# A change to a kernel

A Trainium2 kernel in Tile. Each change is traced through the code before it is run; then its result is given, and at the end why.

## The inputs

From the reference program:

~~~python
D_MODEL = 1024
BATCH = 1
SEQ = 256
DEPTH = 1
N_HEADS = 8
HEAD_DIM = 64
ATTN_WIDTH = N_HEADS * HEAD_DIM
MOBA_BLOCK = 256
MOBA_TOPK = 3
Q_CHUNK = 64
ROPE_THETA = 500000.0
ROT_DIM = HEAD_DIM // 4
CONV_GROUPS = 8
CONV_WIDTH = 512
CONV_K = 3
D_FF = 2816
FFN_CONV_K = 3
GATE_WIDTH = 2 * D_MODEL
IN_WIDTH = 3 * ATTN_WIDTH + 3 * CONV_WIDTH + GATE_WIDTH
DEEPNORM_ALPHA = (2.0 * DEPTH) ** 0.25
DEEPNORM_BETA = (8.0 * DEPTH) ** -0.25
LN_EPS = 1e-5
kernel_name = "hybrid_moba_shortconv_convffn_deepnorm"
_drawn_inputs = setup_inputs
def setup_inputs(seed: int = 0) -> dict:
    key = jax.random.key(seed)
    ks = jax.random.split(key, 16)
    f32 = jnp.float32
    nrm = lambda k, shape, s: jax.random.normal(k, shape, f32) * s
    return {
        "x": jax.random.normal(ks[0], (BATCH, SEQ, D_MODEL), f32),
        "positions": jnp.broadcast_to(jnp.arange(SEQ, dtype=jnp.int32), (BATCH, SEQ)),
        "w_in": nrm(ks[1], (DEPTH, D_MODEL, IN_WIDTH), D_MODEL ** -0.5),
        "b_gate": nrm(ks[2], (DEPTH, GATE_WIDTH), 0.1),
        "w_attn_out": nrm(ks[3], (DEPTH, ATTN_WIDTH, D_MODEL), ATTN_WIDTH ** -0.5),
        "conv_w_mix": nrm(ks[4], (DEPTH, CONV_K, CONV_WIDTH), CONV_K ** -0.5),
        "w_conv_out": nrm(ks[5], (DEPTH, CONV_WIDTH, D_MODEL), CONV_WIDTH ** -0.5),
        "w_o": nrm(ks[6], (DEPTH, D_MODEL, D_MODEL), DEEPNORM_BETA * D_MODEL ** -0.5),
        "ln1_g": 1.0 + nrm(ks[7], (DEPTH, D_MODEL), 0.02),
        "ln1_b": nrm(ks[8], (DEPTH, D_MODEL), 0.02),
        "w_up": nrm(ks[9], (DEPTH, D_MODEL, 2 * D_FF), D_MODEL ** -0.5),
        "conv_w_ffn": nrm(ks[10], (DEPTH, FFN_CONV_K, 2 * D_FF), FFN_CONV_K ** -0.5),
        "w_down": nrm(ks[11], (DEPTH, D_FF, D_MODEL), DEEPNORM_BETA * D_FF ** -0.5),
        "ln2_g": 1.0 + nrm(ks[12], (DEPTH, D_MODEL), 0.02),
        "ln2_b": nrm(ks[13], (DEPTH, D_MODEL), 0.02),
    }
def setup_inputs(seed=0):
    import zlib
    import numpy as np
    out = dict(_drawn_inputs(seed))
    spreads = {}
    factors = {'b_gate': 5.188, 'ln1_g': 2.749, 'ln1_b': 2.867, 'ln2_g': 2.891, 'ln2_b': 2.747}
    for name, (base, spread) in spreads.items():
        noise = np.random.default_rng([zlib.crc32(name.encode()), seed]).standard_normal(out[name].shape)
        drawn = base * np.exp(spread * noise) if base else spread * noise
        out[name] = __import__('jax').numpy.asarray(drawn.astype(out[name].dtype))
    for name, factor in factors.items():
        out[name] = (out[name] * factor).astype(out[name].dtype)
    return out
~~~

## The kernel

This version passes the check below. Parts that the changes do not touch are left out, as marked.

~~~python
import math
from contextlib import ExitStack
import concourse.bass as bass
import concourse.tile as tile
from concourse import mybir
from concourse._compat import with_exitstack
F32 = mybir.dt.float32
F32R = mybir.dt.float32r
BF16 = mybir.dt.bfloat16
I32 = mybir.dt.int32
U16 = mybir.dt.uint16
AF = mybir.ActivationFunctionType
ALU = mybir.AluOpType
P = 128
S = 256
D = 1024
KT = D // P
H = 8
HD = 64
AW = 512
CW = 512
DFF = 2816
NP = DFF // P
ALPHA = 2.0 ** 0.25
EPS = 1e-5
SCALE = 1.0 / math.sqrt(HD)
NEG = -1e30
INV_FREQ = [1.0, 0.1939227432012558, 0.03760603070259094, 0.007292664609849453,
            0.0014142135623842478, 0.00027424818836152554, 5.318295734468848e-05,
            1.0313385246263351e-05]
TWO_PI = 6.283185307179586
PI_LO = 3.1415925
MAGIC = 12582912.0
def two_pi_parts(n, bits):
    parts, rest = [], TWO_PI
    for _ in range(n):
        e = math.floor(math.log2(rest))
        q = 2.0 ** (e - bits + 1)
        c = math.floor(rest / q) * q
        parts.append(c)
        rest -= c
    parts.append(rest)
    return parts
CHUNK = 2048
PIECES = {0: (0, 256, 768, 1280, 1792), 1: (0, 768, 1792), **{c: (0, 1024, 2048) for c in range(36, 41)}}
OFF_B, OFF_C, OFF_H, OFF_G = 3 * AW, 3 * AW + CW, 3 * AW + 2 * CW, 3 * AW + 3 * CW
TAIL = 8
LAST = 4
DOWNS = {3: 2, 4: 1, 5: 2, 6: 2, 7: 1, 8: 2, 9: 2, 10: 2}
def ffn_order():
    out, d = [], 0
    for c in range(NP // 2):
        out.extend(("up", c, v) for v in range(4))
        for _ in range(DOWNS.get(c, 0)):
            out.append(("dn", d, 0))
            d += 1
    out.extend(("dn", i, 0) for i in range(d, NP))
    assert d == NP - TAIL
    return out
def plan():
    chunks, units, first = [], [], {}
    def chunk(*us):
        c, off = len(chunks), 0
        chunks.append([])
        for k, n, blocks in us:
            chunks[c].append(len(units))
            units.append((c, off, k, n, blocks))
            off += k * n
        assert off <= CHUNK
    def mark(name):
        first[name] = len(units)
    def rows(w, k):
        chunk(*[(1, D, [(w, k + u, k + u + 1, 0, D)]) for u in range(2)])
    mark("qkv")
    for k in range(KT):
        chunk((1, S, [("xT", k, k + 1, 0, S)]),
              (2, 512, [("w_in", k, k + 1, 0, 1024)]),
              (1, 512, [("w_in", k, k + 1, 1024, 1536)]))
    for off in (OFF_H, OFF_C, OFF_B):
        mark(off)
        for half in range(2):
            chunk(*[(2, 512, [("w_in", k, k + 1, off, off + 512) for k in (4 * half + 2 * u, 4 * half + 2 * u + 1)])
                    for u in range(2)])
    for nb in range(4):
        mark(("g", nb))
        for half in range(2):
            chunk(*[(2, 512, [("w_in", k, k + 1, OFF_G + nb * 512, OFF_G + nb * 512 + 512)
                              for k in (4 * half + 2 * u, 4 * half + 2 * u + 1)]) for u in range(2)])
    for nh in range(2):
        for nm in ("co", "ao"):
            mark((nm, nh))
            chunk(*[(2, 512, [(nm, k, k + 1, nh * 512, nh * 512 + 512) for k in (2 * u, 2 * u + 1)]) for u in range(2)])
    mark("wo")
    for k in range(0, 8, 2):
        rows("w_o", k)
    order = ffn_order()
    for o in range(0, len(order), 2):
        us = []
        for e, (kind, c, v) in enumerate(order[o:o + 2]):
            if kind == "up":
                first.setdefault(("up", c), len(units) + e)
                us.append((2, 512, [("w_up", k, k + 1, a + (2 * c + i) * P, a + (2 * c + i + 1) * P)
                                    for k in (2 * v, 2 * v + 1) for i in range(2) for a in (0, DFF)]))
            else:
                first["dn", c] = len(units) + e
                us.append((1, D, [("w_dn", c, c + 1, 0, D)]))
        chunk(*us)
    return chunks, units, first
def transfers(chunks, units):
    out, at = [], 0
    for c, us in enumerate(chunks):
        end = units[us[-1]][1] + units[us[-1]][2] * units[us[-1]][3]
        cuts = PIECES.get(c, (0, end))
        assert cuts[-1] == end
        out.append([])
        for a, b in zip(cuts, cuts[1:]):
            out[c].append((a, b, at))
            at += P * (b - a)
    return out
@with_exitstack
def layer_kernel(ctx: ExitStack, tc: tile.TileContext, x, wpack, cpack, b_gate, ln1_g, ln1_b, ln2_g, ln2_b, out):
    nc = tc.nc
    cst = ctx.enter_context(tc.tile_pool(name="cst", bufs=1))
    big = ctx.enter_context(tc.tile_pool(name="big", bufs=1))
    wp = ctx.enter_context(tc.tile_pool(name="wp", bufs=1))
    tmp = ctx.enter_context(tc.tile_pool(name="tmp", bufs=1))
    psum = ctx.enter_context(tc.tile_pool(name="psum", bufs=4, space=bass.MemoryType.PSUM))
    single = ExitStack()
    ps_pool = single.enter_context(tc.tile_pool(name="qk", bufs=2, space=bass.MemoryType.PSUM))
    ctx.enter_context(tc.manual_schedule())
    def acc_bank(name):
        return psum.tile([P, 512], F32, tag="acc", name=name)
    def ps_bank(name):
        return ps_pool.tile([P, 512], F32, tag="ps", name=name)
    def scratch(shape, name, bufs=None, tag="scr"):
        return tmp.tile(shape, F32, tag=tag, name=name, bufs=bufs or 5)
    halves = None
    xr = None
    RAW_BUFS, HL_BUFS = 4, 11
    RAW_HOMES = {4: "d8", 5: "e8", 6: "rows", 7: "x"}
    EARLY = RAW_BUFS + len(RAW_HOMES)
    chunks, plan_units, U = plan()
    blocks = transfers(chunks, plan_units)
    units = [dict(chunk=c, off=off, shape=(k, n), h=None, l=None) for c, off, k, n, _ in plan_units]
    raws = []
    hold = []
    def issue_dma(c):
        c = min([c] + hold)
        while len(raws) <= c and len(raws) < len(chunks):
            i = len(raws)
            if i in RAW_HOMES:
                t = big.tile([P, CHUNK], F32, tag=RAW_HOMES[i], name=f"raw{i}")
            else:
                t = wp.tile([P, CHUNK], F32, tag="raw", name=f"raw{i}", bufs=RAW_BUFS)
            raws.append(t)
            for j, (a, b, off) in enumerate(blocks[i]):
                queue = nc.scalar if i == 0 and j % 2 else nc.sync
                queue.dma_start(t[:, a:b], wpack[off:off + P * (b - a)].rearrange("(p n) -> p n", p=P))
    def issue_ready():
        while len(raws) < len(chunks) and all(units[u]["l"] is not None for u in chunks[len(raws) - RAW_BUFS]):
            n = len(raws)
            issue_dma(n)
            if len(raws) == n:
                return
    def load_xr():
        nonlocal xr
        xr = big.tile([P, 2, D], F32, tag="x", name="xr")
        nc.sync.dma_start(xr, x[0].rearrange("(t p) d -> p t d", p=P))
    LAST_UNITS = [U["dn", i] for i in range(NP - LAST, NP)]
    negmean = cst.tile([P, LAST], F32, name="negmean")
    def alloc(u, part, tag):
        k, n = units[u]["shape"]
        units[u][part] = wp.tile([P, k, n], F32R, tag=tag, name=f"{tag}{u}", bufs=HL_BUFS)
    def split_start(u):
        issue_dma(units[u]["chunk"] + RAW_BUFS - 1)
        alloc(u, "h", "wh")
        alloc(u, "l", "wl")
        return units[u]["h"], units[u]["l"]
    def split_h(u):
        issue_dma(units[u]["chunk"] + RAW_BUFS - 1)
        alloc(u, "h", "wh")
        if u in LAST_UNITS:
            j = LAST_UNITS.index(u)
            nc.scalar.activation(units[u]["h"], raw_of(u), AF.Identity, bias=negmean[:, j:j + 1])
        else:
            nc.scalar.activation(units[u]["h"], raw_of(u), AF.Copy)
        if u + MEAN_AHEAD in LAST_UNITS:
            row_mean(u + MEAN_AHEAD)
    MEAN_AHEAD = 3
    def row_mean(u):
        j = LAST_UNITS.index(u)
        raw = raw_of(u)[:, 0]
        nc.scalar.activation(raw, raw, AF.Copy, accum_out=negmean[:, j:j + 1])
        nc.gpsimd.tensor_scalar(negmean[:, j:j + 1], negmean[:, j:j + 1], -1.0 / D, None, op0=ALU.mult)
    def split_l(u):
        alloc(u, "l", "wl")
        if u in LAST_UNITS:
            j = LAST_UNITS.index(u)
            nc.vector.scalar_tensor_tensor(units[u]["l"], raw_of(u), negmean[:, j:j + 1], units[u]["h"].bitcast(F32),
                                           op0=ALU.add, op1=ALU.subtract)
        else:
            nc.vector.tensor_tensor(units[u]["l"], raw_of(u), units[u]["h"].bitcast(F32), op=ALU.subtract)
    def raw_of(u):
        un = units[u]
        k, n = un["shape"]
        return raws[un["chunk"]][:, un["off"]:un["off"] + k * n].rearrange("p (k n) -> p k n", k=k)
    def split_part(u, k0, k1, eng=None):
        un = units[u]
        hl_split(un["h"][:, k0:k1], un["l"][:, k0:k1], raw_of(u)[:, k0:k1], eng)
    def split(u, eng=None):
        if u < len(units) and units[u]["h"] is None:
            split_start(u)
            split_part(u, 0, units[u]["shape"][0], eng)
        elif u < len(units) and units[u]["l"] is None:
            split_l(u)
    def low(l, src, h):
        nc.vector.tensor_tensor(l, src, h.bitcast(F32), op=ALU.subtract)
    def hl_split(h, l, src, eng=None):
        nc.scalar.activation(h, src, AF.Copy)
        (eng or nc.vector).tensor_tensor(l, src, h.bitcast(F32), op=ALU.subtract)
    issue_dma(1)
    warm = acc_bank("warm")
    def warm_up(n):
        some = nc.const_aps.tensor(1.0, (P, P), BF16)
        for i in range(n):
            nc.tensor.matmul(warm[:, 0:P], some, some, start=True, stop=True)
    warm_up(31)
    mask = scratch([P, 512], "mask", tag="fc", bufs=2)
    for c in range(3):
        nc.gpsimd.memset(mask[:, c * P:(c + 1) * P], 0.0)
    nc.gpsimd.affine_select(out=mask[:, 256:384], in_=mask[:, 256:384], compare_op=ALU.is_ge, fill=NEG, base=0,
                            pattern=[[-1, P]], channel_multiplier=1)
    nc.gpsimd.affine_select(out=mask[:, 0:128], in_=mask[:, 0:128], compare_op=ALU.is_ge, fill=NEG, base=0,
                            pattern=[[-1, P]], channel_multiplier=1)
    MASK = [mask[:, 0:128], mask[:, 128:384]]
    PCOL = [slice(0, 128), slice(128, 384)]
    neghalf = cst.tile([P, 1], F32, name="neghalf")
    nc.gpsimd.memset(neghalf, -0.5)
    neghalf2 = cst.tile([P, 1], F32, name="neghalf2")
    invf = cst.tile([P, 8], F32, name="invf")
    for i, f in enumerate(INV_FREQ):
        nc.gpsimd.memset(invf[:, i:i + 1], f)
    consts = cst.tile([P, 146 + 2 * KT], F32, name="consts")
    nc.sync.dma_start(consts, cpack)
    posi = consts[:, 144:146].bitcast(I32)
    LN1G, LN1B = (consts[:, 146 + i * KT:146 + (i + 1) * KT] for i in range(2))
    xT = big.tile([P, KT, 2, S], F32R, tag="xT", name="xT")
    xh, xl = xT[:, :, 0], xT[:, :, 1]
    def w_ffn(tap, j):
        return consts[:, tap * 44 + j:tap * 44 + j + 1]
    def w_mix(tap, j):
        return consts[:, 132 + tap * 4 + j:133 + tap * 4 + j]
    cs = cst.tile([P, 2, 2, 8], F32, name="cs")
    RT = {}
# ... lines 255 to 279 left out
    def mm3(o, ah, al, bh, bl, start, stop):
        nc.tensor.matmul(o, ah, bh, start=start, stop=False)
        nc.tensor.matmul(o, ah, bl, start=False, stop=False)
        nc.tensor.matmul(o, al, bh, start=False, stop=stop)
    def unit_rows(u, k0, banks, ah, al, first, last, ts=(0, 1)):
        un = units[u]
        nk = un["shape"][0]
        for t in ts:
            for k in range(nk):
                mm3(banks[t], ah[:, k0 + k, t * P:(t + 1) * P], al[:, k0 + k, t * P:(t + 1) * P],
                    un["h"][:, k, :], un["l"][:, k, :], first and k == 0, last and k == nk - 1)
    LA = 4
    MIXW = (0, 0, 0, 0)
    MIXS = (10, 10, 8, 11)
    YH = (5, 6, 7, 8, 8, 9, 10, 10, 11, 11, 12, 13, 13, 14, 14, 15, 16, 17, 17, 18, 18, 18, 18, 18)
    YL = (4, 5, 6, 7, 8, 8, 9, 10, 10, 11, 11, 11, 12, 13, 13, 14, 14, 16, 17, 17, 18, 18, 18, 18)
    QK = [ps_pool.tile([P, 2, AW], F32, tag="qk", name=f"qk{t}") for t in range(2)]
    qkH = qkHT = None
    qkT = big.tile([P, 2, 2, KT, P], F32R, tag="b16", name="qkT")
    vpt = big.tile([P, 3584], F32R, tag="c16", name="vpt")
    vp = vpt[:, 0:2048].rearrange("p (t g n) -> p t g n", t=2, g=4)
    PT = vpt[:, 2048:3584].rearrange("p (a j n) -> p a j n", a=2, j=2)
    aT = yT = None
    def qk_plain(t, m):
        nonlocal qkH
        if qkH is None:
            qkH = big.tile([P, 2, 2, 2 * AW], U16, tag="rows", name="qkH")
        src = QK[t][:, m].bitcast(U16).rearrange("p (h d w) -> p w h d", d=HD, w=2)
        dst = qkH[:, t].rearrange("p w (m h d) -> p w m h d", m=2, d=HD)
        nc.scalar.activation(dst[:, :, m, :, 16:HD], src[:, :, :, 16:HD], AF.Copy)
    def rope(t):
        xv = QK[t].rearrange("p a (h d) -> p (a h) d", d=HD)[:, :, 0:16].rearrange("p h (i f) -> p h i f", i=2)
        a = scratch([P, 16, 2, 8], f"ra{t}")
        b = scratch([P, 16, 2, 8], f"rb{t}")
        co = cs[:, 0, t][:, None, None, :].to_broadcast([P, 16, 2, 8])
        si = cs[:, 1, t][:, None, None, :].to_broadcast([P, 16, 2, 8])
        nc.vector.tensor_tensor(a, xv, co, op=ALU.mult)
        nc.vector.tensor_tensor(b, xv, si, op=ALU.mult)
        nc.vector.tensor_tensor(a[:, :, 0, :], a[:, :, 0, :], b[:, :, 1, :], op=ALU.subtract)
        nc.vector.tensor_tensor(a[:, :, 1, :], a[:, :, 1, :], b[:, :, 0, :], op=ALU.add)
        dst = qkH[:, t].rearrange("p w (h d) -> p w h d", d=HD)[:, :, :, 0:16]
        nc.vector.tensor_copy(dst, a.rearrange("p h i f -> p (h i f)").bitcast(U16).rearrange("p (h d w) -> p w h d", d=16, w=2))
    def qk_transpose(t):
        nonlocal qkHT
        if qkHT is None:
            qkHT = big.tile([P, 2, 16, P], U16, tag="x", name="qkHT")
        nc.sync.dma_start_transpose(qkHT[:, t], qkH[:, t].rearrange("p w n -> p (w n)"))
    QW = {}
    def qk_words(e, t):
        w = QW[e, t] = scratch([P, 2, S], f"qw{e}{t}", tag="pr", bufs=2)
        src = qkHT[:, t].rearrange("p (w m g) q -> p w m (g q)", w=2, m=2)[:, :, :, e * 256:(e + 1) * 256]
        dst = w.rearrange("p m n -> p (m n)").bitcast(U16)
        if STEPS["qwE"][2 * e + t]:
            nc.vector.tensor_copy(dst.rearrange("p (m n w) -> p w m n", m=2, w=2), src)
        else:
            nc.scalar.activation(dst.rearrange("p (m n w) -> p m n w", m=2, w=2), src.rearrange("p w m n -> p m n w"), AF.Copy)
    def qk_part(a, e, t):
        return qkT[:, a, t].rearrange("p (m g) q -> p m (g q)", m=2)[:, :, e * 256:(e + 1) * 256]
    def qk_h(e, t):
        nc.scalar.activation(qk_part(0, e, t), QW[e, t], AF.Copy)
    def qk_l(e, t):
        low(qk_part(1, e, t), QW[e, t], qk_part(0, e, t))
    SB, SM, PR = {}, {}, {}
    def scores(ps):
        for p in ps:
            SB[p] = [ps_bank(f"s{p}_{j}") for j in range(2)]
        for p in ps:
            for t in (1, 0):
                for a, b in ((0, 0), (0, 1), (1, 0))[::2 - t]:
                    for j in range(2):
                        hs = slice(j * HD, (j + 1) * HD)
                        o = SB[p][j][:, t * 256:t * 256 + 256].rearrange("p (a n) -> p a n", a=2)
                        k = qkT[hs, b, :, 4 + p] if t == 1 else qkT[hs, :, 0, 4 + p]
                        if t == 0 and a == 1:
                            o, k = o[:, 0], qkT[hs, 0, 0, 4 + p]
                        nc.tensor.matmul(o, qkT[hs, a, t, p], k, start=a == b, stop=a == 1)
    def masked(p):
        st = tmp.tile([P, 16], F32, tag="st", name=f"st{p}", bufs=4)
        if p == 2:
            SM["late"] = big.tile([P, 2, 2, 384], F32, tag="rows", name="sm23")
# ... lines 360 to 371 left out
    def exps(p):
        sm, st = SM[p]
        for t in range(2):
            for j in range(2):
                i = 2 * t + j
                nc.scalar.activation(sm[:, j, PCOL[t]], sm[:, j, PCOL[t]], AF.Exp, bias=st[:, 4 + i:5 + i],
                                     accum_out=st[:, 8 + i:9 + i])
        PR[p] = (sm, st)
    def normalize(p):
        pr, st = PR[p]
        nc.vector.reciprocal(st[:, 12:16], st[:, 8:12])
        for t in range(2):
            for j in range(2):
                i = 2 * t + j
                nc.vector.tensor_scalar(pr[:, j, PCOL[t]], pr[:, j, PCOL[t]], st[:, 12 + i:13 + i], None, op0=ALU.mult)
    def words(p):
        return PR[p][0].rearrange("p j n -> p (j n)").bitcast(U16).rearrange("p (n h) -> p h n", h=2)
    def probs_halves(p):
        nonlocal halves
        if p == 0:
            halves = big.tile([P, 2, 1536], U16, tag="x", name="halves")
        nc.vector.tensor_copy(halves[:, 0].rearrange("p (h n) -> p h n", h=2), words(p))
    def probs_T(p):
        nc.sync.dma_start_transpose(halves[:, 1].rearrange("p (m q) -> p m q", q=P), halves[:, 0])
    def probs_words(p):
        src = halves[:, 1].rearrange("p (h n) -> p h n", h=2)
        if STEPS["wE"][p]:
            nc.vector.tensor_copy(words(p), src)
        else:
            nc.scalar.activation(words(p).rearrange("p h n -> p n h"), src.rearrange("p h n -> p n h"), AF.Copy)
    def probs_h(p):
        nc.scalar.activation(PT[:, 0], PR[p][0], AF.Copy)
    def probs_l(p):
        low(PT[:, 1], PR[p][0], PT[:, 0])
    def attend(p):
        o = PR[p, "o"] = [ps_bank(f"av{p}_{j}").rearrange("p (a s) -> p a s", a=2) for j in range(2)]
        for j in range(2):
            js = slice(j * P, (j + 1) * P)
            nc.tensor.matmul(o[j], vp[:, 0, p, js], PT[:, :, j, 0:256], start=True, stop=False)
            nc.tensor.matmul(o[j][:, :, P:S], vp[:, 1, p, js], PT[:, :, j, 256:384], start=False, stop=True)
    def attend_out(p):
        PR[p, "c"] = [scratch([P, 2, S], f"ac{p}_{j}") for j in range(2)]
        for j in range(2):
            nc.scalar.activation(PR[p, "c"][j][0:HD], PR[p, "o"][j][HD:P], AF.Copy)
    def attend_sum(p):
        c, o = PR[p, "c"], PR[p, "o"]
        for j in range(2):
            nc.vector.tensor_tensor(c[0][j * HD:(j + 1) * HD], o[j][0:HD], c[j][0:HD], op=ALU.add)
        nc.vector.tensor_tensor(c[0][:, 0], c[0][:, 0], c[0][:, 1], op=ALU.add)
    def attend_h(p):
        nonlocal aT
        if aT is None:
            aT = big.tile([P, 4, 2, S], F32R, tag="d8", name="aT")
        nc.scalar.activation(aT[:, p, 0, :], PR[p, "c"][0][:, 0], AF.Copy)
    def attend_l(p):
        low(aT[:, p, 1, :], PR[p, "c"][0][:, 0], aT[:, p, 0, :])
    beside = {}
    def at(u, part, f, *a):
        beside.setdefault(u, {}).setdefault(part, []).append((f, a))
    def at_once(u, part, f, *a):
        beside.setdefault(u, {}).setdefault(part, []).insert(0, (f, a))
    done = {"h": 0, "l": 0}
    SPLIT_LAST = U[("up", 0)] + 2
    def slot(u, products=None):
# ... lines 436 to 438 left out
        for f, a in mine.get("pe", []) + mine.get("act", []):
            f(*a)
        ahead = AHEAD[u - C0] if 0 <= u - C0 < len(AHEAD) else (LA + 1, LA)
        while done["h"] <= min(u + ahead[0], SPLIT_LAST):
            if units[done["h"]]["h"] is None:
# ... lines 444 to 453 left out
    def v_parts(t):
        o = vp[:, t].rearrange("p g (a d) -> p g a d", d=HD)
        return o[:, :, 0:4:2], o[:, :, 1:4:2], banks[2][t].rearrange("p (g j d) -> p g j d", g=4, j=2)
    def evac_v():
        for t in range(2):
            h, _, b = v_parts(t)
            nc.scalar.activation(h, b, AF.Copy)
    def v_low(t):
        h, l, b = v_parts(t)
        low(l, b, h)
    def open_ps():
        nonlocal ps_pool
        single.close()
        ps_pool = single.enter_context(tc.tile_pool(name="ps", bufs=4, space=bass.MemoryType.PSUM))
    C0 = U[OFF_H]
    EARLY_SPLITS = C0 + 6
    STEPS = dict(vl=[3, 0],
# ... lines 471 to 504 left out
    AHEAD = list(zip(STEPS["lah"], STEPS["lal"]))
    def on(engine, step, f, *a):
        u, part = divmod(step, 2)
        at(C0 + u, (("act", "act2"), ("first", "dve"))[engine][part], f, *a)
# ... lines 509 to 534 left out
    def x_split(k):
        issue_dma(max(k + RAW_BUFS - 1, min(k, RAW_BUFS) + EARLY - 1))
        if k == 1:
            nc.vector.tensor_copy(xh[:, k, :], raws[k][:, 0:S])
            low(xl[:, k, :], raws[k][:, 0:S], xh[:, k, :])
        else:
            hl_split(xh[:, k, :], xl[:, k, :], raws[k][:, 0:S])
    def qkv_split(k):
        if k < KT:
            x_split(k)
            u = U["qkv"] + 3 * k + 1
            if k < 3:
                split_start(u)
                split_part(u, 0, 1)
                split_part(u, 1, 2)
            split(u)
            split(u + 1)
    def qkv_weights(k, m):
        ua, ub = (units[U["qkv"] + 3 * k + 1 + e] for e in range(2))
        return (ub["h"][:, 0, :], ub["l"][:, 0, :]) if m == 2 else (ua["h"][:, m, :], ua["l"][:, m, :])
    banks = [[QK[t][:, m] for t in range(2)] for m in range(2)] + [[acc_bank(f"v{t}") for t in range(2)]]
    def qkv_passes(k, m, ts, ps):
        wh, wl = qkv_weights(k, m)
        for t in ts:
            for p in ps:
                nc.tensor.matmul(banks[m][t], (xl if p == 2 else xh)[:, k, t * P:(t + 1) * P], wl if p == 1 else wh,
                                 start=k == 0 and p == 0, stop=k == KT - 1 and p == 2)
    def low_last(k, m):
        for p in (0, 2, 1):
            qkv_passes(k, m, (0, 1), (p,))
    w0, wh0, wl0 = (a[:, 0] for a in (raw_of(1), *split_start(1)))
    def first_q(c, ps, n=256):
        cc = slice(c * 256, c * 256 + n)
        for p in ps:
            for t in range(2):
                nc.tensor.matmul(banks[0][t][:, cc], (xl if p == 2 else xh)[:, 0, t * P:(t + 1) * P],
                                 (wl0 if p == 1 else wh0)[:, cc], start=c == 0 and p == 0, stop=False)
    issue_dma(EARLY - 1)
    nc.scalar.activation(xh[:, 0, 0:P], raws[0][:, 0:P], AF.Copy)
# ... lines 574 to 580 left out
    for c in range(2):
        cc = slice(c * 256, c * 256 + 256)
        low(wl0[:, cc], w0[:, cc], wh0[:, cc])
        first_q(c, (1,))
# ... lines 585 to 596 left out
    for k in range(1, KT):
        for m in range(3):
            if KT - 3 <= k < KT - 1 and m < 2:
                split(C0 + 2 * (k - KT + 3) + m)
            if k == 1:
# ... lines 602 to 618 left out
    CB = {}
    z16 = big.tile([P, 4096], U16, tag="e8", name="z16")
    b16 = big.tile([P, 4096], U16, tag="d8", name="b16")
    def planes(a):
        return a.rearrange("p (w n) -> p w n", w=2)
    def h_copy(t):
        CB["z", t] = scratch([P, 512], f"cz{t}")
        nc.scalar.activation(CB["z", t], CB["h"][t], AF.Copy)
    def z_mul(t):
        nc.vector.tensor_tensor(CB["z", t], CB["c"][t], CB["z", t], op=ALU.mult)
    def z_halves(t):
        dst, src = planes(z16[:, t * 1024:(t + 1) * 1024]), CB["z", t].bitcast(U16).rearrange("p (n w) -> p w n", w=2)
        if STEPS["zhE"][t]:
            nc.vector.tensor_copy(dst, src)
        else:
            nc.scalar.activation(dst, src, AF.Copy)
    def turn(t, a):
        nc.sync.dma_start_transpose(a[:, 2048:].rearrange("p (m t q) -> p m t q", t=2, q=P)[:, :, t], a[:, t * 1024:(t + 1) * 1024])
    def turned(a, pr):
        return planes(a[:, 2048:])[:, :, pr * 512:(pr + 1) * 512].rearrange("p w (e s) -> p w e s", e=2)
    def join(eng, dst, src):
        if eng:
            nc.vector.tensor_copy(dst, src)
        else:
            nc.scalar.activation(dst.rearrange("p w e s -> p e s w"), src.rearrange("p w e s -> p e s w"), AF.Copy)
    def conv1(pr):
        z = CB["z", "T", pr] = scratch([P, 2, S + 2], f"z{pr}", tag="z", bufs=1)
        nc.vector.memset(z[:, :, 0:2], 0.0)
        dst = z.rearrange("p e s -> p (e s)").bitcast(U16).rearrange("p (e s w) -> p w e s", e=2, w=2)[:, :, :, 2:S + 2]
        join(STEPS["c1E"][pr], dst, turned(z16, pr))
    def b_halves(t):
        nc.scalar.activation(planes(b16[:, t * 1024:(t + 1) * 1024]), CB["b"][t].bitcast(U16).rearrange("p (n w) -> p w n", w=2), AF.Copy)
        turn(t, b16)
    def b_words(pr):
        CB["b", pr] = scratch([P, 2, S], f"cb{pr}")
        dst = CB["b", pr].rearrange("p e s -> p (e s)").bitcast(U16).rearrange("p (e s w) -> p w e s", e=2, w=2)
        join(STEPS["bjE"][pr], dst, turned(b16, pr))
    def conv2_act(pr, e):
        if e == 0:
            CB["t", pr] = scratch([P, 2, S], f"ct{pr}")
        nc.scalar.activation(CB["t", pr][:, e], CB["z", "T", pr][:, e, 2:S + 2], AF.Copy, scale=w_mix(2, 2 * pr + e))
    def conv2_dve(pr, e):
        z, t = CB["z", "T", pr], CB["t", pr]
        for tap in (1, 0):
            nc.vector.scalar_tensor_tensor(t[:, e], z[:, e, tap:S + tap], w_mix(tap, 2 * pr + e), t[:, e],
                                           op0=ALU.mult, op1=ALU.add)
    def conv3(pr):
        t = CB["t", pr]
        nc.vector.tensor_tensor(t, CB["b", pr], t, op=ALU.mult)
    def conv4_act(pr):
        nonlocal yT
        if yT is None:
            yT = big.tile([P, 4, 2, S], F32R, tag="e8", name="yT")
        nc.scalar.activation(yT[:, 2 * pr:2 * pr + 2, 0, :], CB["t", pr], AF.Copy)
    def conv4_dve(pr):
        low(yT[:, 2 * pr:2 * pr + 2, 1, :], CB["t", pr], yT[:, 2 * pr:2 * pr + 2, 0, :])
# ... lines 675 to 689 left out
    GB = {}
    gates = None
    def bias_load(nb):
        b = GB["bias", nb] = scratch([P, 512], f"bg{nb}", tag="fc", bufs=2)
        nc.sync.dma_start(b, bass.AP(tensor=b_gate.tensor, offset=b_gate.offset + nb * 512, ap=[[0, P], [1, 512]]))
    def gate_part(nb, t):
        return gates[:, t, nb * 512:(nb + 1) * 512]
    def gate_add(nb, t):
        nonlocal gates
        if gates is None:
            gates = big.tile([P, 2, 2 * D], F32, tag="b16", name="gates")
        nc.vector.tensor_tensor(gate_part(nb, t), GB[nb][t], GB["bias", nb], op=ALU.add)
    def gate(nb, t):
        nc.scalar.activation(gate_part(nb, t), gate_part(nb, t), AF.Sigmoid)
# ... lines 704 to 713 left out
    def load_ln(tag, name, vectors):
        t = big.tile([P, 2, D], F32, tag=tag, name=name)
        for i, g in enumerate(vectors):
            nc.sync.dma_start(t[:, i, :], bass.AP(tensor=g.tensor, offset=g.offset, ap=[[0, P], [1, D]]))
        return t
    def load_ln1():
        nonlocal ln1
        ln1 = load_ln("rows", "ln1", (ln1_g, ln1_b))
# ... lines 722 to 727 left out
    mT = big.tile([P, 2, KT, S], F32R, tag="c16", name="mT")
    mix16 = big.tile([P, 4, 2, 1024], U16, tag="xT", name="mix16")
    Y0, W0 = U["co", 0], U["wo"]
    M = {}
    def mix_mul(t, nh, e):
        m = M[t, nh, "m", e] = scratch([P, 512], f"m{t}{nh}{e}")
        nc.vector.tensor_tensor(m, gate_part(2 * e + nh, t), M.pop((t, nh, e)), op=ALU.mult)
    def mix_add(t, nh):
        m = M[t, nh, "m", 0]
        nc.vector.tensor_tensor(m, m, M.pop((t, nh, "m", 1)), op=ALU.add)
    def mix_half(t, nh, turned):
        return mix16[:, 2 * t + nh, turned]
    def mix_halves(t, nh):
        nc.scalar.activation(planes(mix_half(t, nh, 0)), M.pop((t, nh, "m", 0)).bitcast(U16).rearrange("p (n w) -> p w n", w=2), AF.Copy)
        nc.sync.dma_start_transpose(mix_half(t, nh, 1).rearrange("p (m q) -> p m q", q=P), mix_half(t, nh, 0))
    def mix_words(t, nh):
        w = M[t, nh, "w"] = scratch([P, 512], f"mw{t}{nh}")
        if MIXW[2 * nh + t]:
            nc.vector.tensor_copy(w.bitcast(U16).rearrange("p (n w) -> p w n", w=2), planes(mix_half(t, nh, 1)))
        else:
            nc.scalar.activation(w.bitcast(U16).rearrange("p (n w) -> p n w", w=2), planes(mix_half(t, nh, 1)).rearrange("p w n -> p n w"), AF.Copy)
    def mix_part(a, t, nh):
        return mT[:, a, 4 * nh:4 * nh + 4, t * P:(t + 1) * P]
    def mix_h(t, nh):
        nc.scalar.activation(mix_part(0, t, nh), M[t, nh, "w"].rearrange("p (j t) -> p j t", t=P), AF.Copy)
    def mix_l(t, nh):
        low(mix_part(1, t, nh), M[t, nh, "w"].rearrange("p (j t) -> p j t", t=P), mix_part(0, t, nh))
    def y_rows(s):
        t, nh, e, v = s // 4 % 2, s // 8, 1 - s // 2 % 2, s % 2
        un, src = units[U[("ao", "co")[e], nh] + v], (aT, yT)[e]
        if v == 0:
            M[t, nh, e] = ps_bank(f"y{t}{nh}{e}")
        for k in range(2):
            mm3(M[t, nh, e], src[:, 2 * v + k, 0, t * P:(t + 1) * P], src[:, 2 * v + k, 1, t * P:(t + 1) * P],
                un["h"][:, k], un["l"][:, k], v == 0 and k == 0, v == 1 and k == 1)
    Y = {}
    def y_at(s, part, f, *a):
        Y.setdefault((s, part), []).append((f, a))
    for i in range(4):
        t, nh = i % 2, i // 2
# ... lines 768 to 774 left out
    def y_slot(s, h, l):
# ... lines 776 to 779 left out
        if s == 16:
            hold.append(len(raws) - 1)
        while done["h"] <= h:
            if units[done["h"]]["h"] is None:
                split_h(done["h"])
            done["h"] += 1
        for f, a in mine.get("act2", []) + mine.get("first", []) + Y.pop((s, "first"), []):
            f(*a)
        while done["l"] <= l:
            if units[done["l"]]["l"] is None:
                split_l(done["l"])
            done["l"] += 1
        for f, a in mine.get("dve", []) + Y.pop((s, "post"), []):
            f(*a)
        if s == 16:
            hold.clear()
            issue_ready()
    for s in range(16):
        y_rows(s)
        y_slot(s, Y0 + YH[s], Y0 + YL[s])
    single.close()
    pairs = ctx.enter_context(tc.tile_pool(name="pairs", bufs=2, space=bass.MemoryType.PSUM))
    def ps_pair(name):
        return pairs.tile([P, 2, 512], F32, tag="pair", name=name)
    def norm_stats(r, stats, pieces):
        mv = tmp.tile([P, 4], F32, tag="mv", name="mv", bufs=4)
        nc.vector.bn_aggr(mv[:, 0:2], stats[:, 0:pieces, :])
        nc.gpsimd.tensor_tensor(mv[:, 3:4], mv[:, 1:2], neghalf, op=ALU.pow)
        return mv
    def norm_apply(o, r, mv, g, b):
        nc.vector.scalar_tensor_tensor(o, r, mv[:, 0:1], g, op0=ALU.subtract, op1=ALU.mult)
        nc.vector.scalar_tensor_tensor(o, o, mv[:, 3:4], b, op0=ALU.mult, op1=ALU.add)
    x1 = big.tile([P, 2, D], F32, tag="d8", name="x1")
    x1T = big.tile([P, KT, 2, S], F32R, tag="xT", name="x1T")
    def with_eps(stats):
        nc.vector.tensor_scalar(stats[:, 0, 2:3], stats[:, 0, 2:3], EPS * D, None, op0=ALU.add)
    def residual(t, nh, bank, res, r, stats, piece, c0, c1):
        nc.vector.scalar_tensor_tensor(r[:, c0:c1], res[:, t, c0:c1], ALPHA, bank[:, c0 - nh * 512:c1 - nh * 512],
                                       op0=ALU.mult, op1=ALU.add)
        nc.vector.bn_stats(stats[:, piece, :], r[:, c0:c1])
        if piece == 0:
            with_eps(stats)
    def wo_rows(k, t, banks, nhs=(0, 1)):
        un = units[U["wo"] + k]
        for nh in nhs:
            mm3(banks[nh], mT[:, 0, k, t * P:(t + 1) * P], mT[:, 1, k, t * P:(t + 1) * P],
                un["h"][:, 0, nh * 512:(nh + 1) * 512], un["l"][:, 0, nh * 512:(nh + 1) * 512], k == 0, k == 7)
    r1 = [xr[:, t] for t in range(2)]
    st1 = [tmp.tile([P, 4, 6], F32, tag="stats", name=f"stats{t}", bufs=2) for t in range(2)]
    banks = [acc_bank(f"o0{nh}") for nh in range(2)]
    for k in range(8):
        for i in range(2):
            wo_rows(4 * (k // 4) + 2 * (k % 2) + i, 0, banks, (k // 2 % 2,))
        y_slot(16 + k, Y0 + YH[16 + k], Y0 + YL[16 + k])
        if k == 3:
            nc.scalar.activation(neghalf2, neghalf, AF.Silu)
        if k == 5:
            residual(0, 0, banks[0], xr, r1[0], st1[0], 0, 0, 512)
    residual(0, 1, banks[1], xr, r1[0], st1[0], 1, 512, 1024)
    mv0 = norm_stats(r1[0], st1[0], 2)
    assert not beside
    banks = [acc_bank(f"o1{nh}") for nh in range(2)]
    u0 = U[("up", 0)]
    for k in range(4):
        wo_rows(k, 1, banks)
    X1_PIECES = (0, 256, 512, D)
    X1H = {}
    mv1 = [mv0]
    def x1_half(t, i, turned):
        if t not in X1H:
            X1H[t] = big.tile([P, 2, 2048], U16, tag="e8", name=f"x1h{t}")
        return X1H[t][:, turned, 2 * X1_PIECES[i]:2 * X1_PIECES[i + 1]]
    def norm_part(t, i, between=None, *a):
        cc = slice(X1_PIECES[i], X1_PIECES[i + 1])
        if t == 0:
            norm_apply(x1[:, t, cc], r1[t][:, cc], mv1[t], ln1[:, 0, cc], ln1[:, 1, cc])
        else:
            nc.vector.tensor_scalar(x1[:, t, cc], r1[t][:, cc], mv1[t][:, 0:1], mv1[t][:, 3:4], op0=ALU.subtract, op1=ALU.mult)
        if between:
            between(*a)
        nc.scalar.activation(x1_half(t, i, 0).rearrange("p (w n) -> p w n", w=2),
                             x1[:, t, cc].bitcast(U16).rearrange("p (n w) -> p w n", w=2), AF.Copy)
        nc.sync.dma_start_transpose(x1_half(t, i, 1).rearrange("p (m q) -> p m q", q=P), x1_half(t, i, 0))
    def x1_high(t, i):
        n = X1_PIECES[i + 1] - X1_PIECES[i]
        js = slice(X1_PIECES[i] // P, X1_PIECES[i + 1] // P)
        w = scratch([P, n], f"x1w{t}{i}")
        nc.scalar.activation(w.bitcast(U16).rearrange("p (n w) -> p n w", w=2),
                             x1_half(t, i, 1).rearrange("p (w n) -> p n w", w=2), AF.Copy)
        ts, w = slice(t * P, (t + 1) * P), w.rearrange("p (j t) -> p j t", t=P)
        for j in range(js.start, js.stop) if t else ():
            o = w[:, j - js.start]
            nc.scalar.activation(o, o, AF.Identity, scale=LN1G[:, j:j + 1], bias=LN1B[:, j:j + 1])
        nc.scalar.activation(x1T[:, js, 0, ts], w, AF.Copy)
        return x1T[:, js, 1, ts], w, x1T[:, js, 0, ts]
    FT = {}
    PB = {}
    def f_tile(i):
        g = i // 8
        if g not in FT:
            FT[g] = big.tile([P, 8, 2, S], F32R, tag=("b16", "c16", "b16")[g], name=f"f{g}")
        return FT[g][:, i % 8]
    def ffn1_act(i):
        PB["c", i] = scratch([P, 2, S], f"fc{i}", tag="fc", bufs=2)
        for a, j in ((0, i), (1, NP + i)):
            nc.scalar.activation(PB["c", i][:, a], PB[i][:, a * S:(a + 1) * S], AF.Copy, scale=w_ffn(2, j))
    def ffn1_dve(i):
        pb = PB[i]
        for a, j in ((0, i), (1, NP + i)):
            c = PB["c", i][:, a]
            nc.vector.scalar_tensor_tensor(c[:, 1:S], pb[:, a * S:a * S + S - 1], w_ffn(1, j), c[:, 1:S],
                                           op0=ALU.mult, op1=ALU.add)
            nc.vector.scalar_tensor_tensor(c[:, 2:S], pb[:, a * S:a * S + S - 2], w_ffn(0, j), c[:, 2:S],
                                           op0=ALU.mult, op1=ALU.add)
    def ffn2_act(i):
        PB["s", i] = scratch([P, S], f"fs{i}")
        nc.scalar.activation(PB["s", i], PB["c", i][:, 0], AF.Silu)
    def ffn2_dve(i):
        PB["f", i] = scratch([P, S], f"ff{i}")
        nc.vector.tensor_tensor(PB["f", i], PB.pop(("s", i)), PB.pop(("c", i))[:, 1], op=ALU.mult)
    def ffn3_act(i):
        nc.scalar.activation(f_tile(i)[:, 0, :], PB["f", i], AF.Copy)
    def ffn3_dve(i):
        ft = f_tile(i)
        nc.vector.tensor_tensor(ft[:, 1, :], PB.pop(("f", i)), ft[:, 0, :].bitcast(F32), op=ALU.subtract)
    UT = {}
    def rows_halves(c, t):
        if c not in UT:
            UT[c] = big.tile([P, 4096], U16, tag=("rows", "x")[c % 2], name=f"up16_{c}")
        half = UT[c][:, t * 1024:(t + 1) * 1024]
        nc.scalar.activation(half.rearrange("p (w n) -> p w n", w=2),
                             PB["rows", c][t].bitcast(U16).rearrange("p (n w) -> p w n", w=2), AF.Copy)
        turned = UT[c][:, 2048:4096].rearrange("p (m t q) -> p m t q", t=2, q=P)
        nc.sync.dma_start_transpose(turned[:, :, t], half)
    def rows_words(c, i, eng):
        PB[2 * c + i] = scratch([P, 512], f"pb{2 * c + i}")
        src = UT[c][:, 2048:4096].rearrange("p (w i n) -> p i w n", w=2, i=2)[:, i]
        if eng:
            nc.vector.tensor_copy(PB[2 * c + i].bitcast(U16).rearrange("p (n w) -> p w n", w=2), src)
        else:
            nc.scalar.activation(PB[2 * c + i].bitcast(U16).rearrange("p (n w) -> p n w", w=2), src.rearrange("p w n -> p n w"),
                                 AF.Copy)
    def nothing(*_):
        pass
    def words_act(i):
        if JOIN[i] == 0:
            rows_words(i // 2, i % 2, 0)
    def words_dve(i):
        if JOIN[i] == 1:
            rows_words(i // 2, i % 2, 1)
    def rows_act(c):
        for t in range(2):
            rows_halves(c, t)
    JOIN = {i: 1 for i in range(NP)}
    FFN = ((nothing, nothing), (ffn1_act, ffn1_dve), (ffn2_act, ffn2_dve), (ffn3_act, ffn3_dve),
           (rows_act, nothing), (words_act, words_dve))
    hold.append(units[u0 + 8]["chunk"])
    norm_part(0, 0)
    norm_part(0, 1)
    split_h(u0 + 4)
    for f, a in Y.pop((24, "first")):
        f(*a)
    for nh in range(2):
        for k in range(4, 8):
            wo_rows(k, 1, banks, (nh,))
    norm_part(0, 2)
    split_h(u0 + 5)
    split_l(u0 + 4)
    residual(1, 0, banks[0], xr, r1[1], st1[1], 0, 0, 512)
    low(*x1_high(0, 0))
    low(*x1_high(0, 1))
    split_h(u0 + 3)
    split_l(u0 + 5)
    residual(1, 1, banks[1], xr, r1[1], st1[1], 1, 512, 1024)
    last = x1_high(0, 2)
    mv1.append(norm_stats(r1[1], st1[1], 2))
    low(*last)
    split_h(u0 + 6)
    norm_part(1, 0)
    norm_part(1, 1)
    split_l(u0 + 3)
    norm_part(1, 2, split_h, u0 + 7)
    hold.clear()
    issue_ready()
    split_l(u0 + 6)
    split_l(u0 + 7)
    low(*x1_high(1, 0))
    low(*x1_high(1, 1))
    for i, op in enumerate((ALU.mult, ALU.add)):
        nc.vector.tensor_tensor(x1[:, 1], x1[:, 1], ln1[:, i], op=op)
    def block_rows(c, v, t, bank):
        unit_rows(U[("up", c)] + v, 2 * v, {t: bank}, x1T[:, :, 0], x1T[:, :, 1], v == 0, v == 3, ts=(t,))
    dacc = [[acc_bank(f"d{t}{nh}") for nh in range(2)] for t in range(2)]
    def down(i, ts=(0, 1), nhs=(0, 1)):
        un = units[U["dn", i]]
        ft = f_tile(i)
        for t in ts:
            for nh in nhs:
                mm3(dacc[t][nh], ft[:, 0, t * P:(t + 1) * P], ft[:, 1, t * P:(t + 1) * P],
                    un["h"][:, 0, nh * 512:(nh + 1) * 512], un["l"][:, 0, nh * 512:(nh + 1) * 512],
                    i == 0, i == (NP - 1 if t == 0 else NP - LAST - 1))
    def down_on(i, bank, c0, c1):
        un = units[U["dn", i]]
        ft = f_tile(i)
        for a, w in ((0, "h"), (0, "l"), (1, "h")):
            nc.tensor.matmul(bank, ft[:, a, P:2 * P], un[w][:, 0, c0:c1], start=False, stop=a == 1 and i == NP - 1,
                             skip_group_check=True)
    seq = [("h", (c, v + w, t), U[("up", c)] + v + w) for t in range(2) for v in (0, 2) for c in range(2) for w in range(2)]
    half_steps = len(seq)
    for kind, c, v in ffn_order()[8:]:
        seq.append(("u", (c, v), U[("up", c)] + v) if kind == "up" else ("d" if c < NP - TAIL else "t", c, U["dn", c]))
    tail_from = len(seq) - TAIL
    steps = {}
    def step(k, *stages):
        steps.setdefault(k, []).extend(stages)
    def tile_steps(k, i):
        step(k, (5, i))
        for st in (1, 2, 3):
            step(k + st, (st, i))
    for i, k in enumerate((16, 17, 18, 19)):
        tile_steps(k, i)
    for k, (kind, i, u) in enumerate(seq):
        if kind == "u" and i[1] == 3:
            step(k, (4, i[0]))
            for e in range(2):
                tile_steps(k + (2 if i[0] == NP // 2 - 1 else 3) + e, 2 * i[0] + e)
    seen, ahead_of = [], []
    for kind, i, u in seq:
        if u not in seen:
            seen.append(u)
        ahead_of.append(len(seen))
    done = {}
    def wanted(k, n):
        if k < half_steps:
            return min(16, (9, 9, 10)[k - 5] - (n == LA) if k < 8 else k + 3 - (n == LA))
        return ahead_of[min(len(seq) - 1, k + n)]
    def slot(k, stages):
        if k >= half_steps:
            issue_ready()
        for st, i in stages:
            FFN[st][0](i)
        la = LA + (k >= 18) + (k >= 22) + (k >= 30) + (k >= 56)
        while done["h"] < wanted(k, la + 1):
            split_h(seen[done["h"]])
            done["h"] += 1
        first = k >= tail_from + 2
        for st, i in stages if first else ():
            FFN[st][1](i)
        while done["l"] < wanted(k, la):
            split_l(seen[done["l"]])
            done["l"] += 1
        for st, i in () if first else stages:
            FFN[st][1](i)
    done.update(h=8, l=8)
    for c in range(4):
        issue_dma(units[u0 + 2 * c]["chunk"] + RAW_BUFS - 1)
    PB["rows", 0], PB["rows", 1] = ([ps_pair(f"u{c}_0")[:, 0], acc_bank(f"u{c}_1")] for c in range(2))
    hold.append(units[u0 + 16]["chunk"])
    for k, (kind, i, u) in enumerate(seq[:tail_from]):
        if k == half_steps:
            hold.clear()
        if kind == "h":
            c, v, t = i
            block_rows(c, v, t, PB["rows", c][t])
            if k == 5:
                low(*x1_high(1, 2))
            if k in (8, 9):
                rows_halves(k - 8, 0)
            if t == 1 and v == 3:
                rows_halves(c, 1)
            if k < 5:
                continue
        elif kind == "u":
            c, v = i
            if v == 0:
                pair = ps_pair(f"u{c}")
                PB["rows", c] = [pair[:, t] for t in range(2)]
            for t in range(2):
                block_rows(c, v, t, pair[:, t])
        else:
            down(i)
        slot(k, steps.pop(k, []))
        if k == 40:
            ln2 = load_ln("e8", "ln2", (ln2_g, ln2_b))
    T0 = NP - TAIL
    for k in range(TAIL):
        if k == TAIL - 2:
            down(T0, (1,), (0,))
            down(T0 + 1, (1,), (0,))
        down(T0 + k, (0,), (0, 1) if k < TAIL - 2 else (0,))
        slot(tail_from + k, steps.pop(tail_from + k, []))
    assert not steps
    for k in range(TAIL - 2, TAIL):
        down(T0 + k, (0,), (1,))
    for nh in range(2):
        for k in range(2 - 2 * nh, TAIL - LAST):
            down(T0 + k, (1,), (nh,))
    sums = tmp.tile([P, 8], F32, tag="sums", name="sums", bufs=1)
    def seed(c, o, bank, cc):
        nc.vector.scalar_tensor_tensor(o, x1[:, 1, cc], ALPHA, bank, op0=ALU.mult, op1=ALU.add, accum_out=sums[:, c:c + 1])
    cols3 = (slice(0, 512), slice(512, 768), slice(768, D))
    pairs = [ps_pair(f"e{c}") for c in range(2)]
    tail_banks = (dacc[1][0], *(pair[:, 0, 0:256] for pair in pairs))
    r0 = x1[:, 0]
    stats = tmp.tile([P, 4, 6], F32, tag="stats", name="rstats", bufs=2)
    for nh in range(2):
        residual(0, nh, dacc[0][nh], x1, r0, stats, nh, nh * 512, nh * 512 + 512)
    mv = norm_stats(r0, stats, 2)
    seed(0, dacc[1][0], dacc[1][0], cols3[0])
    for c in range(2):
        cc = slice(c * 512, (c + 1) * 512)
        norm_apply(r0[:, cc], r0[:, cc], mv, ln2[:, 0, cc], ln2[:, 1, cc])
        if c == 0:
            for e in (1, 2):
                seed(e, tail_banks[e], dacc[1][1][:, 256 * e - 256:256 * e], cols3[e])
            nc.vector.tensor_tensor(sums[:, 3:4], sums[:, 1:2], sums[:, 2:3], op=ALU.add)
            nc.vector.tensor_scalar(sums[:, 4:5], sums[:, 0:1], sums[:, 3:4], -1.0 / D, op0=ALU.add, op1=ALU.mult)
    nc.sync.dma_start(out[0, 0:P, :], r0)
    for bank, cc in zip(tail_banks, cols3):
        for i in range(NP - LAST, NP):
            down_on(i, bank, cc.start, cc.stop)
    res = wp.tile([P, CHUNK], F32, tag="raw", name="res", bufs=RAW_BUFS)
    stats = tmp.tile([P, 4, 6], F32, tag="stats", name="rstats1", bufs=2)
    mv = tmp.tile([P, 4], F32, tag="mv", name="mv", bufs=4)
    def scaled(c):
        nc.vector.scalar_tensor_tensor(res[:, cols3[c]], tail_banks[c], sums[:, 4:5], ln2[:, 0, cols3[c]],
                                       op0=ALU.add, op1=ALU.mult)
    for piece, bank in enumerate((tail_banks[0][:, 0:256], tail_banks[0][:, 256:512], *tail_banks[1:])):
        nc.vector.bn_stats(stats[:, piece, :], bank)
        if piece == 1:
            with_eps(stats)
        if piece in (1, 2):
            scaled(piece - 1)
    nc.vector.bn_aggr(mv[:, 0:2], stats)
    nc.gpsimd.tensor_tensor(mv[:, 3:4], mv[:, 1:2], neghalf, op=ALU.pow)
    scaled(2)
    for cc in (slice(0, 256), slice(256, 640), slice(640, D)):
        nc.vector.scalar_tensor_tensor(res[:, cc], res[:, cc], mv[:, 3:4], ln2[:, 1, cc], op0=ALU.mult, op1=ALU.add)
        nc.sync.dma_start(out[0, P:2 * P, cc], res[:, cc])
_INS = ['x', 'b_gate', 'ln1_g', 'ln1_b', 'ln2_g', 'ln2_b']
def packed(inputs):
    import numpy as np
    f = {k: np.asarray(v) for k, v in inputs.items()}
    mats = dict(xT=f["x"][0].T, w_in=f["w_in"][0], ao=f["w_attn_out"][0], co=f["w_conv_out"][0], w_o=f["w_o"][0],
                w_up=f["w_up"][0], w_dn=f["w_down"][0])
    chunks, units, _ = plan()
    rows = np.zeros((len(chunks), P, CHUNK), np.float32)
    for c, off, k, n, blocks in units:
        for w, k0, k1, c0, c1 in blocks:
            m = (k1 - k0) * (c1 - c0)
            rows[c, :, off:off + m] = mats[w][k0 * P:k1 * P, c0:c1].reshape(k1 - k0, P, c1 - c0).transpose(1, 0, 2).reshape(P, m)
            off += m
    wpack = np.concatenate([rows[c, :, a:b].ravel() for c, cuts in enumerate(transfers(chunks, units)) for a, b, _ in cuts])
    cpack = np.concatenate([f["conv_w_ffn"][0].reshape(3, 2 * NP, P).transpose(2, 0, 1).reshape(P, 6 * NP),
                            f["conv_w_mix"][0].reshape(3, 4, P).transpose(2, 0, 1).reshape(P, 12),
                            f["positions"][0].astype(np.int32).reshape(2, P).T.copy().view(np.float32),
                            f["ln1_g"].reshape(KT, P).T, f["ln1_b"].reshape(KT, P).T], axis=1)
    return dict(wpack=wpack, cpack=np.ascontiguousarray(cpack))
def kernel(**inputs):
    import numpy as np
    import concourse.bacc as bacc
    from concourse.bass_utils import run_bass_kernel_spmd
    nc = bacc.Bacc("TRN2", target_bir_lowering=False, num_devices=1, dynamic_dma_scratch_size=256)
    arrays, aps = {}, {}
    for name, a in {**{n: np.ascontiguousarray(inputs[n]) for n in _INS}, **packed(inputs)}.items():
        arrays[f"in_{name}"] = a
        aps[name] = nc.dram_tensor(f"in_{name}", a.shape, mybir.dt.from_np(a.dtype), kind="ExternalInput").ap()
    o = nc.dram_tensor("out_0", (1, S, D), F32, kind="ExternalOutput").ap()
    with tile.TileContext(nc) as tc:
        layer_kernel(tc, *(aps[n] for n in ("x", "wpack", "cpack", "b_gate", "ln1_g", "ln1_b", "ln2_g", "ln2_b")), o)
    r = run_bass_kernel_spmd(nc, [arrays], core_ids=[0])
    return r.results[0]["out_0"]
~~~

## The check

Each version is built for the chip and then run in the instruction-level simulator with its race detector on. The run must end, and the outputs must be finite and agree with the reference within bounds. A version can fail by a data race, a semaphore race, a deadlock, NaN or inf, wrong values, a read of memory that it has not written, or a refusal by the build. The simulator fills memory that was never written with NaN and refuses most reads of bytes that still belong to an earlier tile. Tile gives a tile its slot at its first write; tiles of one tag take their slots in the order in which the code first writes them, while other ready work may be reordered; a deadlock over slots is found when the kernel is built.

## Change 1, to the kernel above

~~~diff
--- before.py
+++ after.py
@@ -28,6 +28,7 @@
 INV_FREQ = [1.0, 0.1939227432012558, 0.03760603070259094, 0.007292664609849453,
             0.0014142135623842478, 0.00027424818836152554, 5.318295734468848e-05,
             1.0313385246263351e-05]
+ROWS = mybir.DependencyInfo(mybir.DependencyClass.Sync, mybir.DependencyReason.DATA)
 TWO_PI = 6.283185307179586
 PI_LO = 3.1415925
 MAGIC = 12582912.0
@@ -970,7 +971,26 @@
     def block_rows(c, v, t, bank):
         unit_rows(U[("up", c)] + v, 2 * v, {t: bank}, x1T[:, :, 0], x1T[:, :, 1], v == 0, v == 3, ts=(t,))
     dacc = [[acc_bank(f"d{t}{nh}") for nh in range(2)] for t in range(2)]
+    def down_pairs(i):
+        un = units[U["dn", i]]
+        ft = f_tile(i)
+        order = [[(t, nh) for t in ts for nh in range(2)] for ts in ((0, 1), (1, 0))]
+        last = {}
+        for s in range(4):
+            now = {}
+            for a, w in ((0, "h"), (0, "l"), (1, "h")):
+                for half in range(2):
+                    t, nh = order[half][s]
+                    r = slice(half * 64, half * 64 + 64)
+                    m = nc.tensor.matmul(dacc[t][nh], ft[r, a, t * P:(t + 1) * P], un[w][r, 0, nh * 512:(nh + 1) * 512],
+                                         start=i == 0 and a == 0 and w == "h" and s < 2, stop=False)
+                    if (t, nh) in last and (a, w) == (0, "h"):
+                        tc.add_manual_dep(m.ins, last[t, nh].ins.name, ROWS, reason="the other row tile's bank")
+                    now[t, nh] = m
+            last.update(now)
     def down(i, ts=(0, 1), nhs=(0, 1)):
+        if len(ts) == len(nhs) == 2:
+            return down_pairs(i)
         un = units[U["dn", i]]
         ft = f_tile(i)
         for t in ts:
~~~

### Trace

1. The diff, hunk by hunk.
   - Hunk 1 adds the module constant `ROWS`, a `DependencyInfo` of class `Sync`. It touches no buffer.
   - Hunk 2 adds `down_pairs(i)`. It reads `ft = f_tile(i)` and `un["h"]`, `un["l"]` in partition halves 0:64 and 64:128. It writes the four `dacc` banks in 24 matmuls with contraction 64, and adds manual edges from a local dict `last`.
   - Hunk 2 also makes `down` return `down_pairs(i)` when `len(ts) == len(nhs) == 2`. No tag, pool or tile size changes, so no space sum arises.

2. Which calls take the new path? `else: down(i)` in the loop over `seq[:tail_from]` uses the default arguments. The tail calls pass `(0,)` or `(1,)` for `ts`, so they keep the old 128-row code. `DOWNS` sums to 2+1+2+2+1+2+2+2 = 14, which equals `NP - TAIL` = 22 - 8. The new path therefore covers i = 0..13. After block c=3 the sequence holds dn 0 and dn 1 directly one after the other. The pairs (3,4), (5,6), (8,9), (10,11) and (12,13) are also adjacent; 2 and 7 stand alone.

3. One call by hand. `order[0]` is (0,0),(0,1),(1,0),(1,1); `order[1]` is (1,0),(1,1),(0,0),(0,1).
   - s=0: rows 0:64 write bank (0,0), rows 64:128 write (1,0).
   - s=1: rows 0:64 write (0,1), rows 64:128 write (1,1).
   - s=2: rows 0:64 write (1,0), rows 64:128 write (0,0).
   - s=3: rows 0:64 write (1,1), rows 64:128 write (0,1).
   
   Each step issues three products per half, alternating halves. Each bank thus gets hh, hl and lh for both halves, the same six partial sums that `mm3` over 128 rows gave in three. The arithmetic is complete.

4. Are the start flags right? For i=0, `start` is true only for `a == 0 and w == "h" and s < 2`. At s=0 that opens (0,0) and (1,0), at s=1 (0,1) and (1,1), once per bank. At s=2 and s=3 the flag is false, so these accumulate. Each `dacc` tile is its own 2 KiB bank, so no start clears another group's bits. `stop=False` throughout matches the old code, where the stop falls at `NP - 1` or `NP - LAST - 1`, both in the tail. No wrong value arises here.

5. Are the operands legal? `ft[r, a, t*P:(t+1)*P]` is 64 partitions by 128 columns, and `un[w][r, 0, ...]` is 64 by 512, both starting at partition 0 or 64. Output is 128 partitions by 512 fp32, one bank. `scores` already issues F32R matmuls with `hs = slice(j * HD, (j + 1) * HD)`, so these row tiles occur in the given kernel. The writers of the read bytes are `ffn3_act`, `ffn3_dve`, `split_h` and `split_l`, the same as before, over all partitions. The slices stay inside them.

6. Can the two halves run together in one bank? The row halves are distinct row tiles of the array. The Trainium skill's PSUM page says different row tiles may not access the same bank at once, that the hardware does not arbitrate, and that software must synchronize them. Queue order on TensorE is not such synchronization. `scores` respects this: half j writes its own bank `SB[p][j]`. In `down_pairs` the two halves of one step also use different banks, since t differs.

7. Inside a call, a bank changes row tile between s=0 and s=2, and between s=1 and s=3. At s=2 half 0, `(t, nh)` = (1,0) is in `last` with the s=0 half-1 matmul `(1,"h")`, the last of its three products. The line `tc.add_manual_dep(m.ins, last[t, nh].ins.name, ROWS, ...)` orders the first new product behind it. Half 1 at s=2 gets the edge for (0,0), and s=3 gets both edges from s=1. `last.update(now)` runs after each step, so an entry is never from the same step. The edges go from a later matmul to an earlier one on the same in-order queue, so they close no cycle. These four changes are covered.

8. Is the change of row tile between calls covered? `last = {}` stands inside `down_pairs`, so each call forgets the previous one. Run dn 0 then dn 1:
   - dn 0, s=2, half 1 (rows 64:128): three products into (0,0).
   - dn 0, s=3: (1,1) from rows 0:64 and (0,1) from rows 64:128.
   - dn 1, s=0, half 0 (rows 0:64): first product into (0,0).
   
   At that product `(0,0) in last` is false, so no edge is added. The same holds for dn 1 s=0 half 1 into (1,0) after dn 0 s=2 half 0, and for s=1 into (0,1) and (1,1) after dn 0 s=3.

9. One of the closest cases is bank (0,1). Dn 0 writes it from rows 64:128 at s=3; dn 1 writes it from rows 0:64 at s=1. Only the six s=0 products lie between. For bank (0,0) the six s=3 products lie between. That is the same distance as s=0 to s=2 in one call, where the edge was needed.

10. Could another wait order it? Dn 1's operands wait for `split_h` (ScalarE) and `split_l` (VectorE) of its weights and for `ffn3_act` and `ffn3_dve` of its `f_tile`. None of those reads `dacc` or overwrites what dn 0 reads, so none implies dn 0's matmuls ended. The manual waits of dn 0 at s=2 and s=3 reach only back to its s=0 and s=1 products. The waits of dn 1 at s=2 come after the accesses in question. `slot` between the calls issues no TensorE instruction in its printed final form; the earlier `slot` that is partly left out is shadowed by then.

11. Does TensorE order close it? The tensor-engine page gives matmul starts and ends as monotone in program order, which makes a real overlap less likely with six products between. That order does not by itself say a product from the other row tile waits for an earlier one's end, and Tile gives two TensorE writes queue order only, declared insufficient across row tiles. The suspicion stays open and becomes a finding: a PSUM bank conflict that no semaphore orders.

12. Remaining places. Before dn 2 and dn 7 full-height `block_rows` products intervene on the queue, which use both row halves. After dn 13 the tail's 128-row products write the same banks; whether those conflict with a 64-row tile the Trainium skill does not say. `down_on` is unchanged.

13. Weighing. Values, flags, operands and in-call edges hold. The missing edges at the seam of two consecutive downs, first at dn 0 to dn 1 on `dacc[0][0]` and `dacc[1][0]`, leave writes from different row tiles into one bank unordered on every schedule, because `last` is local. The remaining doubt is whether the detector counts in-order TensorE starts as enough. A data race report is the forecast.

Verdict before the run: it fails with a data race (chance of passing: 27 in 100).

### Result

The version failed with a data race.

~~~text
PsumBankConflict: PSUM bank conflict (core 0): PE WRITE(d10_1687) and the earlier PE WRITE(d10_1687) both use PSUM bank 2, partitions 0-31, and nothing orders them: the earlier instruction is PE instruction #992 and engine PE is only synchronized with PE instructions through #890. PSUM collision: two Tensor Engine matmuls from different row tiles (stationary operands at SBUF partitions 64 and 0, tiling mode 64x128) write the same PSUM bank quadrant (partitions 0-127 and 0-127) without ordering. The PE array runs different row tiles of one tiling mode concurrently; on trn2 this is NRT error 1004 (PSUM_COLLISION) at 4 or more fp32 columns per matmul and silently wrong sums at 1-2 columns.
Prior Instruction I-2070 :  PE Matmult out=[dt.float32@d10_1687_set:[[512, 128], [1, 512]]] in=[dt.float32r@wh84_1906_set+65536:[[1024, 64], [1, 512]], dt.float32r@f0_1928_set+262528:[[4096, 64], [1, 128]]] start_tensor_calc=False stop_tensor_calc=False tile_size=(64, 128) tile_position=(64, 0) 
Current Instruction I-2077 :  PE Matmult out=[dt.float32@d10_1687_set:[[512, 128], [1, 512]]] in=[dt.float32r@wh84_1906_set:[[1024, 64], [1, 512]], dt.float32r@f0_1928_set+128:[[4096, 64], [1, 128]]] start_tensor_calc=False stop_tensor_calc=False tile_size=(64, 128) tile_position=(0, 0) 
~~~

## Trying a fix

Both instructions belong to down 0 and write `d10`. The prior one reads `f0` at 262528 = 64 * 4096 + 384: rows 64:128, a=1, t=1, the last product of s=0. I-2077 reads offset 128: rows 0:64, a=0, t=1, the first product of s=2. There `tc.add_manual_dep` did name the prior matmul, yet PE is synchronized only through #890, short of #992. The edge between two TensorE instructions left queue order only, so step 7's reliance on it fails. Each change of a bank's row tile needs a completion that TensorE waits for through another engine. Rewriting one weight column in place supplies it: VectorE waits for the matmuls that read it, and later matmuls wait for VectorE. The seam of step 8 needs alternating orders.

~~~diff
--- before.py
+++ after.py
@@ -29,5 +29,4 @@
             0.0014142135623842478, 0.00027424818836152554, 5.318295734468848e-05,
             1.0313385246263351e-05]
-ROWS = mybir.DependencyInfo(mybir.DependencyClass.Sync, mybir.DependencyReason.DATA)
 TWO_PI = 6.283185307179586
 PI_LO = 3.1415925
@@ -975,18 +974,16 @@
         un = units[U["dn", i]]
         ft = f_tile(i)
-        order = [[(t, nh) for t in ts for nh in range(2)] for ts in ((0, 1), (1, 0))]
-        last = {}
+        e = i % 2
+        order = [[(t, nh) for t in ts for nh in range(2)] for ts in ((e, 1 - e), (1 - e, e))]
         for s in range(4):
-            now = {}
+            if s >= 2:
+                col = un["h"][:, 0, (s - 2) * 512:(s - 2) * 512 + 1]
+                nc.vector.tensor_copy(col, col.bitcast(F32))
             for a, w in ((0, "h"), (0, "l"), (1, "h")):
                 for half in range(2):
                     t, nh = order[half][s]
                     r = slice(half * 64, half * 64 + 64)
-                    m = nc.tensor.matmul(dacc[t][nh], ft[r, a, t * P:(t + 1) * P], un[w][r, 0, nh * 512:(nh + 1) * 512],
-                                         start=i == 0 and a == 0 and w == "h" and s < 2, stop=False)
-                    if (t, nh) in last and (a, w) == (0, "h"):
-                        tc.add_manual_dep(m.ins, last[t, nh].ins.name, ROWS, reason="the other row tile's bank")
-                    now[t, nh] = m
-            last.update(now)
+                    nc.tensor.matmul(dacc[t][nh], ft[r, a, t * P:(t + 1) * P], un[w][r, 0, nh * 512:(nh + 1) * 512],
+                                     start=i == 0 and a == 0 and w == "h" and s < 2, stop=False)
     def down(i, ts=(0, 1), nhs=(0, 1)):
         if len(ts) == len(nhs) == 2:
~~~

Column 0 is read by s=0 and s=2, column 512 by s=1 and s=3, so each copy stands between the two row tiles of its banks. A down now starts every bank on the row tile that ended it before. The copied words are already rounded, so values should stay. No space is added, and program order closes no wait cycle. The doubt is how the detector judges the tail's 128-row products after down 13. Chance of passing: 79 in 100.

The patched version passed the check.

The run confirms in the simulator that the patched order is accepted; it was not run on a chip. The patch cures the fault: the VectorE copies are real waits. It gives up free running of s=2 behind s=0 and of s=3 behind s=1, and adds two copies per down. The alternating orders were not tested alone. "The seam of step 8 needs alternating orders" is too strong: a wait through another engine there would also do. "Through another engine" is too strict as a general need: the rule asks only that software keep the two row tiles apart in one bank.

## Why change 1 failed

The Trainium skill's PSUM page decides the case: different row tiles may not write one bank at the same time, and software must keep them apart. Tile adds only queue order between two TensorE accesses to a bank of one tile. Before the change `down` used full-height products, so no `dacc` bank passed between row tiles. Harm on a chip is unclear: that page measures errors for overlapping row tiles, but the tensor-engine page measures in-order matmul ends.

The trace in hindsight. The trace forecast the right outcome at the wrong place. Step 6 found the deciding rule, but step 7's "These four changes are covered" is false: the reported pair carries such an edge. Step 10 wrongly takes "The manual waits of dn 0 at s=2 and s=3" to be waits that reach dn 0's s=0 and s=1 products. Step 13's "in-call edges hold" and "first at dn 0 to dn 1" fail likewise; the first report is inside dn 0.

Step 13's doubt is settled: the checker does not accept in-order TensorE starts as enough. The failing run stopped before the seam of step 8. The patched version avoids the change of row tile there by alternating the orders. Step 13's "because `last` is local" is not the whole cause even at the seam: a direct edge between two TensorE instructions would have been of the kind that did not count inside the call. Step 12's question about the tail brought no report in the patched run.

To carry over. When row-tiled matmuls hand a PSUM bank to another row tile, check that TensorE really waits for the earlier matmul's completion, as it does here through VectorE, or keep each bank on one row tile; a manual edge between two TensorE instructions did not count as synchronization here.
